# A change to a kernel

A Trainium2 kernel in Tile. Each change is traced through the code before it is run; then its result is given, and at the end why.

## The inputs

From the reference program:

~~~python
D_MODEL = 1024
BATCH = 1
SEQ = 1024
DEPTH = 2
N_MIXERS = 2
HG_HEADS = 8
HG_DK = D_MODEL // HG_HEADS
HG_DV = D_MODEL // HG_HEADS
HG_KDIM = HG_HEADS * HG_DK
HG_VDIM = HG_HEADS * HG_DV
HG_CHUNK = 64
N_HGRN = (DEPTH + 1) // 2
LRU_WIDTH = D_MODEL
LRU_BLOCKS = 4
LRU_BW = LRU_WIDTH // LRU_BLOCKS
CONV_WIDTH = 4
LRU_C = 8.0
N_LRU = DEPTH // 2
D_FF = ((8 * D_MODEL // 3 + 255) // 256) * 256
EPS = 1e-6
kernel_name = "hgrn2_rglru_interleaved_trunk"
_drawn_inputs = setup_inputs
def setup_inputs(seed: int = 0) -> dict:
    key = jax.random.key(seed)
    ks = jax.random.split(key, 24)
    f32 = jnp.float32
    D = D_MODEL
    def nrm(k, shape, fan_in):
        return jax.random.normal(k, shape, f32) * (fan_in ** -0.5)
    x = jax.random.normal(ks[0], (BATCH, SEQ, D), f32)
    norm_mix = 1.0 + 0.02 * jax.random.normal(ks[1], (DEPTH, D), f32)
    norm_ffn = 1.0 + 0.02 * jax.random.normal(ks[2], (DEPTH, D), f32)
    norm_final = 1.0 + 0.02 * jax.random.normal(ks[3], (D,), f32)
    hgrn_w_in = nrm(ks[4], (N_HGRN, D, 2 * HG_KDIM + 2 * HG_VDIM), D)
    hgrn_lb = 0.1 * jax.random.normal(ks[5], (N_HGRN + 1, HG_KDIM), f32)
    hgrn_norm = 1.0 + 0.02 * jax.random.normal(ks[6], (N_HGRN, HG_DV), f32)
    hgrn_w_out = nrm(ks[7], (N_HGRN, HG_VDIM, D), HG_VDIM)
    lru_w_in = nrm(ks[8], (N_LRU, D, 2 * LRU_WIDTH), D)
    lru_conv_w = nrm(ks[9], (N_LRU, CONV_WIDTH, LRU_WIDTH), CONV_WIDTH)
    lru_conv_b = 0.01 * jax.random.normal(ks[10], (N_LRU, LRU_WIDTH), f32)
    lru_wa = nrm(ks[11], (N_LRU, LRU_BLOCKS, LRU_BW, LRU_BW), LRU_BW)
    lru_ba = 0.01 * jax.random.normal(ks[12], (N_LRU, LRU_WIDTH), f32)
    lru_wx = nrm(ks[13], (N_LRU, LRU_BLOCKS, LRU_BW, LRU_BW), LRU_BW)
    lru_bx = 0.01 * jax.random.normal(ks[14], (N_LRU, LRU_WIDTH), f32)
    a0 = jax.random.uniform(ks[15], (N_LRU, LRU_WIDTH), f32, 0.9, 0.999)
    s = a0 ** (1.0 / LRU_C)
    lru_lambda = jnp.log(s) - jnp.log1p(-s)
    lru_w_out = nrm(ks[16], (N_LRU, LRU_WIDTH, D), LRU_WIDTH)
    ffn_w_in = nrm(ks[17], (DEPTH, D, 2 * D_FF), D)
    ffn_w_out = nrm(ks[18], (DEPTH, D_FF, D), D_FF)
    return {"x": x, "norm_mix": norm_mix, "norm_ffn": norm_ffn, "norm_final": norm_final,
            "hgrn_w_in": hgrn_w_in, "hgrn_lb": hgrn_lb, "hgrn_norm": hgrn_norm, "hgrn_w_out": hgrn_w_out,
            "lru_w_in": lru_w_in, "lru_conv_w": lru_conv_w, "lru_conv_b": lru_conv_b,
            "lru_wa": lru_wa, "lru_ba": lru_ba, "lru_wx": lru_wx, "lru_bx": lru_bx,
            "lru_lambda": lru_lambda, "lru_w_out": lru_w_out,
            "ffn_w_in": ffn_w_in, "ffn_w_out": ffn_w_out}
def setup_inputs(seed=0):
    import zlib
    import numpy as np
    out = dict(_drawn_inputs(seed))
    spreads = {}
    factors = {'norm_ffn': 2.933,
     'norm_final': 27.164,
     'hgrn_lb': 6.736,
     'hgrn_norm': 4.136,
     'lru_ba': 200.0,
     'lru_bx': 64.0,
     'lru_conv_b': 8.0,
     'lru_wa': 3.044}
    for name, (base, spread) in spreads.items():
        noise = np.random.default_rng([zlib.crc32(name.encode()), seed]).standard_normal(out[name].shape)
        drawn = base * np.exp(spread * noise) if base else spread * noise
        out[name] = __import__('jax').numpy.asarray(drawn.astype(out[name].dtype))
    for name, factor in factors.items():
        out[name] = (out[name] * factor).astype(out[name].dtype)
    return out
~~~

## The kernel

This version passes the check below.

~~~python
from contextlib import ExitStack
import concourse.bass as bass
import concourse.tile as tile
from concourse import mybir
from concourse.masks import make_identity
from concourse._compat import with_exitstack
F32 = mybir.dt.float32
F32R = mybir.dt.float32r
I32 = mybir.dt.int32
U8 = mybir.dt.uint8
AF = mybir.ActivationFunctionType
ALU = mybir.AluOpType
P = 128
H = 512
EPS = 1e-6
GELU_C = 0.7978845608028654
@with_exitstack
def tile_trunk(
    ctx: ExitStack,
    tc: tile.TileContext,
    x: bass.AP,
    norm_mix: bass.AP,
    norm_ffn: bass.AP,
    norm_final: bass.AP,
    hgrn_w_in: bass.AP,
    hgrn_lb: bass.AP,
    hgrn_norm: bass.AP,
    hgrn_w_out: bass.AP,
    lru_w_in: bass.AP,
    lru_conv_w: bass.AP,
    lru_conv_b: bass.AP,
    lru_wa: bass.AP,
    lru_ba: bass.AP,
    lru_wx: bass.AP,
    lru_bx: bass.AP,
    lru_lambda: bass.AP,
    lru_w_out: bass.AP,
    ffn_w_in: bass.AP,
    ffn_w_out: bass.AP,
    out: bass.AP,
    stop: int = 99,
):
    nc = tc.nc
    _, S, D = x.shape
    KT = D // P
    NHALF = S // H
    CPH = H // P
    DFF = ffn_w_out.shape[1]
    NH = hgrn_w_in.shape[2] // (4 * P)
    NB = lru_wa.shape[1]
    cp = ctx.enter_context(tc.tile_pool(name="const", bufs=1))
    sp = ctx.enter_context(tc.tile_pool(name="work", bufs=2))
    ps = ctx.enter_context(tc.tile_pool(name="psum", bufs=2, space=bass.MemoryType.PSUM))
    BUFS = {"C": 4, "F": 1, "hh": 4, "hl": 4, "raw": 3, "whi": 3, "wlo": 3}
    tt = nc.vector.tensor_tensor
    ts = nc.vector.tensor_scalar
    stt = nc.vector.scalar_tensor_tensor
    act = nc.scalar.activation
    mm = nc.tensor.matmul
    def t2k(tag, name, dtype=F32):
        return sp.tile([P, H], dtype, tag=tag, name=name, bufs=BUFS.get(tag, 2))
    def psb(tag, name):
        return ps.tile([P, H], F32, tag=tag, name=name, bufs={"mm": 4, "lv": 2, "sm": 2}[tag])
    ident = cp.tile([P, P], F32, name="ident")
    make_identity(nc, ident[:])
    ones = cp.tile([P, P], F32, name="ones")
    nc.vector.memset(ones[:], 1.0)
    identi = cp.tile([P, P], U8, name="identi")
    nc.vector.tensor_copy(identi[:], ident[:])
    masks = {}
    for m in (1, 2, 4, 8, 16, 32):
        mf = sp.tile([P, P], F32, tag="dg", name=f"mf{m}")
        nc.gpsimd.memset(mf[:], 0.0)
        v = mf[:].rearrange("p (b h m) -> p b h m", h=2, m=m)[:, :, 1, :]
        nc.gpsimd.memset(v, 1.0)
        nb = P // (2 * m)
        nc.gpsimd.affine_select(
            out=v, in_=v, pattern=[[-2 * m, nb], [0, m]], compare_op=ALU.is_ge, fill=0.0, base=0, channel_multiplier=1
        )
        nc.gpsimd.affine_select(
            out=v, in_=v, pattern=[[2 * m, nb], [0, m]], compare_op=ALU.is_ge, fill=0.0, base=m - 1, channel_multiplier=-1
        )
        mi = cp.tile([P, P], U8, name=f"mask{m}")
        nc.gpsimd.tensor_copy(mi[:], mf[:])
        masks[m] = mi
    xT = [cp.tile([P, S], F32, name=f"xT{d}") for d in range(KT)]
    for t in range(S // P):
        xr = sp.tile([P, D], F32, tag="raw", name=f"xr{t}", bufs=3)
        nc.sync.dma_start(xr[:], x[0, t * P : (t + 1) * P, :])
        for g in range(KT // 4):
            pt = psb("mm", f"ptx{t}_{g}")
            for i in range(4):
                d = 4 * g + i
                nc.tensor.transpose(pt[:, i * P : (i + 1) * P], xr[:, d * P : (d + 1) * P], ident[:])
            for i in range(4):
                d = 4 * g + i
                (nc.vector.tensor_copy if i % 2 else nc.scalar.copy)(
                    xT[d][:, t * P : (t + 1) * P], pt[:, i * P : (i + 1) * P]
                )
    vecs = [
        ("mix", norm_mix.rearrange("l (k p) -> (l k) p", p=P)),
        ("ffn", norm_ffn.rearrange("l (k p) -> (l k) p", p=P)),
        ("fin", norm_final.rearrange("(k p) -> k p", p=P)),
        ("lb", hgrn_lb.rearrange("l (k p) -> (l k) p", p=P)),
        ("hn", hgrn_norm.rearrange("l (k p) -> (l k) p", p=P)),
        ("cw", lru_conv_w.rearrange("j l (k p) -> (j l k) p", p=P)),
        ("cb", lru_conv_b.rearrange("l (k p) -> (l k) p", p=P)),
        ("ba", lru_ba.rearrange("l (k p) -> (l k) p", p=P)),
        ("bx", lru_bx.rearrange("l (k p) -> (l k) p", p=P)),
        ("lam", lru_lambda.rearrange("l (k p) -> (l k) p", p=P)),
    ]
    rows = cp.tile([P, P], F32, name="rows")
    nrows = sum(v.shape[0] for _, v in vecs)
    col = {}
    r0 = 0
    for name, v in vecs:
        nc.scalar.dma_start(rows[r0 : r0 + v.shape[0], :], v)
        col[name] = r0
        r0 += v.shape[0]
    prm_ps = psb("sm", "prm_ps")
    nc.tensor.transpose(prm_ps[:, :nrows], rows[:nrows, :], ident[:nrows, :nrows])
    prm = cp.tile([P, P], F32, name="prm")
    nc.vector.tensor_copy(prm[:, :nrows], prm_ps[:, :nrows])
    def pc(name, i):
        return prm[:, col[name] + i : col[name] + i + 1]
    def pcs(name, i, n):
        return prm[:, col[name] + i : col[name] + i + n]
    def small(name, n=KT):
        return cp.tile([P, n], F32, name=name)
    lbm, lb0, lb1, omlb = small("lbm"), small("lb0"), small("lb1"), small("omlb")
    tt(lbm[:], pcs("lb", 0, KT), pcs("lb", KT, KT), ALU.max)
    tt(lb0[:], pcs("lb", 0, KT), lbm[:], ALU.subtract)
    tt(lb1[:], pcs("lb", KT, KT), lbm[:], ALU.subtract)
    act(lb0[:], lb0[:], AF.Exp)
    act(lb1[:], lb1[:], AF.Exp)
    tt(lb0[:], lb0[:], lb1[:], ALU.add)
    nc.vector.reciprocal(lb0[:], lb0[:])
    tt(omlb[:], lb1[:], lb0[:], ALU.mult)
    sw, sden, ssq, sser = small("sw"), small("sden"), small("ssq"), small("sser")
    nhz, ncz = small("nhz"), small("ncz")
    lam = pcs("lam", 0, KT)
    act(sw[:], lam, AF.Abs)
    act(sw[:], sw[:], AF.Exp, scale=-1.0)
    ts(sden[:], sw[:], 2.0, None, ALU.add)
    nc.vector.reciprocal(sden[:], sden[:])
    tt(sw[:], sw[:], sden[:], ALU.mult)
    tt(ssq[:], sw[:], sw[:], ALU.mult)
    ts(sser[:], ssq[:], 1.0 / 17, 1.0 / 15, ALU.mult, ALU.add)
    for n in (13, 11, 9, 7, 5, 3, 1):
        tt(sser[:], sser[:], ssq[:], ALU.mult)
        ts(sser[:], sser[:], 1.0 / n, None, ALU.add)
    tt(sser[:], sser[:], sw[:], ALU.mult)
    ts(sw[:], lam, -1.0, 0.0, ALU.mult, ALU.max)
    stt(sw[:], sser[:], 2.0, sw[:], ALU.mult, ALU.add)
    ts(nhz[:], sw[:], 4.0, None, ALU.mult)
    ts(ncz[:], sw[:], -8.0, None, ALU.mult)
    def split_w(name, src, shape):
        raw = sp.tile(shape, F32, tag="raw", name=f"raw_{name}", bufs=3)
        nc.sync.dma_start(raw[:], src)
        hi = sp.tile(shape, F32R, tag="whi", name=f"whi_{name}", bufs=3)
        lo = sp.tile(shape, F32R, tag="wlo", name=f"wlo_{name}", bufs=3)
        act(hi[:], raw[:], AF.Copy)
        tt(lo[:], raw[:], hi[:], ALU.subtract)
        return hi, lo
    def w_cols(name, w, c0):
        return split_w(name, w[:, c0 : c0 + P].rearrange("(k p) f -> p k f", p=P), [P, KT, P])
    def w_row(name, w, r):
        return split_w(name, w[r : r + P, :], [P, D])
    def gemm(pt, ops):
        n = len(ops)
        for i, ((wh, wl), (xh, xl)) in enumerate(ops):
            mm(pt, wh, xh, start=(i == 0), stop=False)
            mm(pt, wh, xl, start=False, stop=False)
            mm(pt, wl, xh, start=False, stop=(i == n - 1))
    def rsqrt(name, src, scale, n):
        m = sp.tile([P, n], F32, tag="rs_m", name=f"rm_{name}")
        ts(m[:], src, scale, EPS, ALU.mult, ALU.add)
        yi = sp.tile([P, n], I32, tag="rs_i", name=f"ri_{name}")
        ts(yi[:], m[:].bitcast(I32), -0.5, 1597463007.0, ALU.mult, ALU.add)
        y = yi[:].bitcast(F32)
        for it in range(3):
            a = sp.tile([P, n], F32, tag="rs_a", name=f"ra_{name}_{it}")
            yn = sp.tile([P, n], F32, tag="rs_y", name=f"ry_{name}_{it}")
            tt(a[:], y, y, ALU.mult)
            stt(a[:], a[:], -0.5, m[:], ALU.mult, ALU.mult)
            stt(yn[:], a[:], 1.5, y, ALU.add, ALU.mult)
            y = yn[:]
        return y
    def norm_stats(name, half):
        cs = slice(half * H, (half + 1) * H)
        acc = t2k("F", f"acc_{name}")
        act(acc[:], xT[0][:, cs], AF.Square)
        for d in range(1, KT):
            sq = t2k("A", f"sq_{name}_{d}")
            act(sq[:], xT[d][:, cs], AF.Square)
            tt(acc[:], acc[:], sq[:], ALU.add)
        st = psb("sm", f"st_{name}")
        for i in range(CPH):
            mm(st[:, i : i + 1], acc[:, i * P : (i + 1) * P], ones[:, 0:1], start=True, stop=True)
        return rsqrt(name, st[:, :CPH], 1.0 / D, CPH)
    hcur = {}
    def norm_half(name, wname, wi, half):
        if half == 0:
            hcur["h"] = [sp.tile([P, S], F32R, tag="hnh", name=f"hnh_{name}_{d}", bufs=KT) for d in range(KT)]
            hcur["l"] = [sp.tile([P, S], F32R, tag="hnl", name=f"hnl_{name}_{d}", bufs=KT) for d in range(KT)]
        cs = slice(half * H, (half + 1) * H)
        rs = norm_stats(f"{name}{half}", half)
        bc = psb("sm", f"bc_{name}{half}")
        for i in range(CPH):
            dg = sp.tile([P, P], F32, tag="dg", name=f"dg_{name}{half}_{i}")
            ts(dg[:], ident[:], rs[:, i : i + 1], None, ALU.mult)
            mm(bc[:, i * P : (i + 1) * P], ones[:], dg[:], start=True, stop=True)
        for d in range(KT):
            hn = t2k("B", f"hn_{name}{half}_{d}")
            stt(hn[:], xT[d][:, cs], pc(wname, wi * KT + d), bc[:], ALU.mult, ALU.mult)
            hi, lo = hcur["h"][d][:, cs], hcur["l"][d][:, cs]
            act(hi, hn[:], AF.Copy)
            tt(lo, hn[:], hi, ALU.subtract)
    def hn_ops(ws, half):
        cs = slice(half * H, (half + 1) * H)
        wh, wl = ws
        return [((wh[:, k, :], wl[:, k, :]), (hcur["h"][k][:, cs], hcur["l"][k][:, cs])) for k in range(KT)]
    def out_proj(name, ws, hs, last, after_half=None):
        order = [(d, hf) for hf in range(NHALF) for d in range(KT)] if last else [
            (d, hf) for d in range(KT) for hf in range(NHALF)
        ]
        for d, hf in order:
            po = psb("lv" if not last else "mm", f"po_{name}_{d}_{hf}")
            ds = slice(d * P, (d + 1) * P)
            gemm(po[:], [((w[0][:, ds], w[1][:, ds]), (h[hf][0][:], h[hf][1][:])) for w, h in zip(ws, hs)])
            xs = xT[d][:, hf * H : (hf + 1) * H]
            tt(xs, xs, po[:], ALU.add)
            if last and d == KT - 1 and after_half is not None:
                after_half(hf)
    def split_h(name, src):
        hi = t2k("hh", f"hh_{name}", F32R)
        lo = t2k("hl", f"hl_{name}", F32R)
        act(hi[:], src, AF.Copy)
        tt(lo[:], src, hi[:], ALU.subtract)
        return hi, lo
    def hgrn(after_half):
        w_in, w_out = hgrn_w_in[0], hgrn_w_out[0]
        KD = NH * P
        ats = [cp.tile([P, CPH, P], F32, name=f"at{i}") for i in range(2)]
        for a in ats:
            nc.gpsimd.memset(a[:], 0.0)
        n_at = [0]
        def core(h, half, hd, qt, ft, kt, gt, vt, S0):
            nm = f"{h}_{half}"
            ct = lambda a, c: a[:, c * P : (c + 1) * P]
            at = ats[n_at[0] % 2]
            n_at[0] += 1
            atf = at[:].rearrange("p c t -> p (c t)")
            lv = psb("lv", f"lv0_{nm}")
            for c in range(CPH):
                mm(ct(lv, c), ct(kt, c), ct(qt, c), start=True, stop=True)
            nc.vector.copy_predicated(
                at[:], identi[:].unsqueeze(1).to_broadcast([P, CPH, P]), lv[:].rearrange("p (c t) -> p c t", t=P)
            )
            qp = t2k("D", f"qp_{nm}")
            tt(qp[:], qt[:], ft[:], ALU.mult)
            Tt = t2k("F", f"T_{nm}")
            T, off, m = ft[:], 0, 1
            while m < P:
                lv = psb("lv", f"lv{m}_{nm}")
                if m < 64:
                    for c in range(CPH):
                        mm(ct(lv, c), ct(kt, c), ct(qp, c), start=True, stop=True)
                    nb = P // (2 * m)
                    sel = lambda a: a.rearrange("p c (b h m) -> p c b h m", h=2, m=m)[:, :, :, 1, :]
                    mk = masks[m][:].rearrange("p (b h m) -> p b h m", h=2, m=m)[:, :, 1, :]
                    if m == 1:
                        sq = lambda a: a.rearrange("p c b m -> p c (b m)")
                        mk = mk.rearrange("p b m -> p (b m)").unsqueeze(1).to_broadcast([P, CPH, 64])
                        nc.vector.copy_predicated(
                            at[:].rearrange("p c (b h) -> p c b h", h=2)[:, :, :, 1],
                            mk,
                            lv[:].rearrange("p (c b h) -> p c b h", h=2, c=CPH)[:, :, :, 1],
                        )
                    else:
                        for c in range(CPH):
                            nc.vector.copy_predicated(
                                sel(at[:])[:, c], mk, sel(lv[:].rearrange("p (c t) -> p c t", t=P))[:, c]
                            )
                else:
                    for c in range(CPH):
                        mm(
                            lv[0:64, c * 64 : (c + 1) * 64],
                            kt[:, c * P : c * P + 64],
                            qp[:, c * P + 64 : (c + 1) * P],
                            start=True,
                            stop=True,
                        )
                    nc.vector.tensor_copy(at[0:64, :, 64:P], lv[0:64, : CPH * 64].rearrange("p (c t) -> p c t", t=64))
                n2 = H // (2 * m)
                Tv = T.rearrange("p (n h) -> p n h", h=2)
                qv = qp[:].rearrange("p (n h m) -> p n h m", h=2, m=m)[:, :, 1, :]
                kv = kt[:].rearrange("p (n h m) -> p n h m", h=2, m=m)[:, :, 0, :]
                tt(qv, qv, Tv[:, :, 0:1].to_broadcast([P, n2, m]), ALU.mult)
                tt(kv, kv, Tv[:, :, 1:2].to_broadcast([P, n2, m]), ALU.mult)
                Tn = Tt[:, off : off + n2]
                off += n2
                tt(Tn, Tv[:, :, 0], Tv[:, :, 1], ALU.mult)
                T, m = Tn, 2 * m
            pk = psb("sm", f"pk_{nm}")
            for c in range(CPH):
                nc.tensor.transpose(ct(pk, c), ct(kt, c), ident[:])
            kT = t2k("H", f"kT_{nm}")
            act(kT[:], pk[:], AF.Copy)
            pu = psb("sm", f"pu_{nm}")
            po = psb("mm", f"po_{nm}")
            vs = lambda c: vt[:, c, hd * P : (hd + 1) * P]
            for c in range(CPH):
                mm(ct(pu, c), ct(kT, c), vs(c), start=True, stop=True)
            for c in range(CPH):
                first = half == 0 and c == 0
                mm(ct(po, c), at[:, c, :], vs(c), start=True, stop=first)
                if not first:
                    mm(ct(po, c), ct(qp, c), S0[:], start=False, stop=True)
                if half == NHALF - 1 and c == CPH - 1:
                    continue
                S1 = sp.tile([P, P], F32, tag="S", name=f"S_{nm}_{c}", bufs=3)
                if first:
                    nc.vector.tensor_copy(S1[:], ct(pu, c))
                else:
                    stt(S1[:], S0[:], T[:, c : c + 1], ct(pu, c), ALU.mult, ALU.add)
                S0 = S1
            sq = t2k("A", f"osq_{nm}")
            act(sq[:], po[:], AF.Square)
            ss = sp.tile([P, CPH], F32, tag="ss", name=f"ss_{nm}")
            nc.vector.tensor_reduce(
                ss[:], sq[:].rearrange("p (c v) -> p c v", v=P), mybir.AxisListType.X, ALU.add
            )
            rs = rsqrt(f"o{nm}", ss[:], 1.0 / P, CPH)
            on = t2k("I", f"on_{nm}")
            for c in range(CPH):
                ts(ct(on, c), ct(po, c), rs[:, c : c + 1], None, ALU.mult)
            pt = psb("sm", f"pt_{nm}")
            for c in range(CPH):
                nc.tensor.transpose(ct(pt, c), ct(on, c), ident[:])
            og = t2k("B", f"og_{nm}")
            stt(og[:], pt[:], pc("hn", 0), gt[:], ALU.mult, ALU.mult)
            return split_h(f"o{nm}", og[:]), S0
        def silu_from(tag, name, pt):
            sg = t2k("A", f"sg_{name}")
            act(sg[:], pt[:], AF.Sigmoid)
            o = t2k(tag, f"sl_{name}")
            tt(o[:], sg[:], pt[:], ALU.mult)
            return o
        for hp in range(NH // 2):
            c0 = 2 * KD + hp * 2 * P
            wv = []
            for kk in range(2):
                src = w_in[kk * H : (kk + 1) * H, c0 : c0 + 2 * P].rearrange("(k p) f -> p k f", p=P)
                wv.append(split_w(f"v{hp}_{kk}", src, [P, KT // 2, 2 * P]))
            vts = []
            for half in range(NHALF):
                vt = sp.tile([P, CPH, 2 * P], F32, tag="vt", name=f"vt_{hp}_{half}")
                for c2 in range(CPH // 2):
                    pv = psb("mm", f"pv_{hp}_{half}_{c2}")
                    for cc in range(2):
                        t0 = half * H + (2 * c2 + cc) * P
                        gemm(
                            pv[:, cc * 2 * P : (cc + 1) * 2 * P],
                            [
                                (
                                    (hcur["h"][k][:, t0 : t0 + P], hcur["l"][k][:, t0 : t0 + P]),
                                    (wv[k // 4][0][:, k % 4, :], wv[k // 4][1][:, k % 4, :]),
                                )
                                for k in range(KT)
                            ],
                        )
                    act(vt[:, 2 * c2 : 2 * c2 + 2, :], pv[:].rearrange("p (c f) -> p c f", c=2), AF.Copy)
                vts.append(vt)
            hs = []
            for hd in range(2):
                h = 2 * hp + hd
                wf = w_cols(f"f{h}", w_in, KD + h * P)
                wq = w_cols(f"q{h}", w_in, h * P)
                wg = w_cols(f"g{h}", w_in, 3 * KD + h * P)
                S0 = None
                hh = []
                for half in range(NHALF):
                    nm = f"{h}_{half}"
                    pf = psb("mm", f"pf_{nm}")
                    gemm(pf[:], hn_ops(wf, half))
                    kt = t2k("C", f"k_{nm}")
                    ft = t2k("E", f"f_{nm}")
                    act(kt[:], pf[:], AF.Sigmoid, scale=-1.0)
                    ts(kt[:], kt[:], omlb[:, h : h + 1], None, ALU.mult)
                    ts(ft[:], kt[:], -1.0, 1.0, ALU.mult, ALU.add)
                    pq = psb("mm", f"pq_{nm}")
                    gemm(pq[:], hn_ops(wq, half))
                    qt = silu_from("B", f"q{nm}", pq)
                    pg = psb("mm", f"pg_{nm}")
                    gemm(pg[:], hn_ops(wg, half))
                    gt = silu_from("G", f"g{nm}", pg)
                    o, S0 = core(h, half, hd, qt, ft, kt, gt, vts[half], S0)
                    hh.append(o)
                hs.append(hh)
            ws = [w_row(f"ho{hp}_{i}", w_out, (2 * hp + i) * P) for i in range(2)]
            last = hp == NH // 2 - 1
            out_proj(f"h{hp}", ws, hs, last, after_half)
    def lru(after_half):
        w_in, w_out = lru_w_in[0], lru_w_out[0]
        W = lru_wa.shape[1] * lru_wa.shape[2]
        TB = lru_wa.shape[2] // P
        for n in range(NB):
            ucs, uch = [], []
            for i in range(TB):
                c = n * TB + i
                wu = w_cols(f"u{c}", w_in, W + c * P)
                uc_halves, ucs_halves = [], []
                prev = None
                for half in range(NHALF):
                    nm = f"{c}_{half}"
                    pu = psb("mm", f"pu_{nm}")
                    gemm(pu[:], hn_ops(wu, half))
                    up = sp.tile([P, H + 3], F32, tag="vt", name=f"up_{nm}")
                    if prev is None:
                        nc.vector.memset(up[:, 0:3], 0.0)
                    else:
                        nc.vector.tensor_copy(up[:, 0:3], prev[:, H : H + 3])
                    act(up[:, 3 : H + 3], pu[:], AF.Copy)
                    prev = up
                    uc = t2k("C", f"uc_{nm}")
                    ts(uc[:], up[:, 0:H], pc("cw", c), pc("cb", c), ALU.mult, ALU.add)
                    for tap in range(1, 4):
                        stt(uc[:], up[:, tap : tap + H], pc("cw", tap * KT + c), uc[:], ALU.mult, ALU.add)
                    uc_halves.append(uc)
                    ucs_halves.append(split_h(f"uc{nm}", uc[:]))
                ucs.append(uc_halves)
                uch.append(ucs_halves)
            hs = []
            wab = []
            for gname, w in (("a", lru_wa[0]), ("x", lru_wx[0])):
                wab.append(
                    split_w(f"{gname}{n}", w[n].rearrange("(k p) f -> p k f", p=P), [P, TB, TB * P])
                )
            for i in range(TB):
                c = n * TB + i
                wy = w_cols(f"y{c}", w_in, c * P)
                state = None
                hh = []
                for half in range(NHALF):
                    nm = f"{c}_{half}"
                    gates = []
                    for gi, bname in enumerate(("ba", "bx")):
                        pg = psb("lv", f"pg{gi}_{nm}")
                        wh, wl = wab[gi]
                        sl = slice(i * P, (i + 1) * P)
                        gemm(
                            pg[:],
                            [((wh[:, k, sl], wl[:, k, sl]), (uch[k][half][0][:], uch[k][half][1][:])) for k in range(TB)],
                        )
                        g = t2k("A" if gi else "E", f"gt{gi}_{nm}")
                        act(g[:], pg[:], AF.Sigmoid, bias=pc(bname, c))
                        gates.append(g)
                    r, ig = gates
                    py = psb("mm", f"py_{nm}")
                    gemm(py[:], hn_ops(wy, half))
                    y2 = t2k("G", f"y2_{nm}")
                    act(y2[:], py[:], AF.Square)
                    ts(y2[:], y2[:], 0.044715, 1.0, ALU.mult, ALU.add)
                    tt(y2[:], y2[:], py[:], ALU.mult)
                    act(y2[:], y2[:], AF.Tanh, scale=GELU_C)
                    stt(y2[:], y2[:], 1.0, py[:], ALU.add, ALU.mult)
                    th = t2k("D", f"th_{nm}")
                    act(th[:], r[:], AF.Tanh, scale=nhz[:, c : c + 1])
                    act(r[:], r[:], AF.Exp, scale=ncz[:, c : c + 1])
                    stt(th[:], r[:], 1.0, th[:], ALU.add, ALU.mult)
                    a = t2k("F", f"a_{nm}")
                    ts(a[:], th[:], -1.0, 1.0, ALU.mult, ALU.add)
                    stt(th[:], a[:], 1.0, th[:], ALU.add, ALU.mult)
                    act(th[:], th[:], AF.Sqrt)
                    tt(ig[:], ig[:], ucs[i][half][:], ALU.mult)
                    tt(th[:], th[:], ig[:], ALU.mult)
                    hsn = t2k("H", f"hs_{nm}")
                    nc.vector.tensor_tensor_scan(
                        hsn[:], a[:], th[:], 0.0 if state is None else state[:, H - 1 : H], ALU.mult, ALU.add
                    )
                    state = hsn
                    my = t2k("I", f"my_{nm}")
                    stt(my[:], hsn[:], 0.5, y2[:], ALU.mult, ALU.mult)
                    hh.append(split_h(f"my{nm}", my[:]))
                hs.append(hh)
            ws = [w_row(f"lo{n}_{i}", w_out, (n * TB + i) * P) for i in range(TB)]
            out_proj(f"l{n}", ws, hs, n == NB - 1, after_half)
    def ffn(l, after_half):
        w_in, w_out = ffn_w_in[l], ffn_w_out[l]
        G = 2
        NG = DFF // (G * P)
        for g in range(NG):
            hs = []
            for i in range(G):
                f = g * G + i
                wg = w_cols(f"fg{l}_{f}", w_in, f * P)
                wu = w_cols(f"fu{l}_{f}", w_in, DFF + f * P)
                hh = []
                for half in range(NHALF):
                    nm = f"{l}_{f}_{half}"
                    pg = psb("mm", f"pfg_{nm}")
                    gemm(pg[:], hn_ops(wg, half))
                    pu = psb("mm", f"pfu_{nm}")
                    gemm(pu[:], hn_ops(wu, half))
                    sl = t2k("A", f"fsl_{nm}")
                    act(sl[:], pg[:], AF.Silu)
                    hv = t2k("B", f"fh_{nm}")
                    tt(hv[:], sl[:], pu[:], ALU.mult)
                    hh.append(split_h(f"f{nm}", hv[:]))
                hs.append(hh)
            ws = [w_row(f"fo{l}_{g}_{i}", w_out, (g * G + i) * P) for i in range(G)]
            out_proj(f"f{l}_{g}", ws, hs, g == NG - 1, after_half)
    def final_half(half):
        cs = slice(half * H, (half + 1) * H)
        rs = norm_stats(f"fin{half}", half)
        xw = []
        for d in range(KT):
            ts(xT[d][:, cs], xT[d][:, cs], pc("fin", d), None, ALU.mult)
        for i in range(CPH):
            t0 = half * H + i * P
            ot = sp.tile([P, D], F32, tag="raw", name=f"ot{half}_{i}", bufs=3)
            for g in range(KT // 4):
                pt = psb("mm", f"ptf{half}_{i}_{g}")
                for j in range(4):
                    nc.tensor.transpose(pt[:, j * P : (j + 1) * P], xT[4 * g + j][:, t0 : t0 + P], ident[:])
                if g % 2:
                    ts(ot[:, g * H : (g + 1) * H], pt[:], rs[:, i : i + 1], None, ALU.mult)
                else:
                    act(ot[:, g * H : (g + 1) * H], pt[:], AF.Copy, scale=rs[:, i : i + 1])
            nc.sync.dma_start(out[0, t0 : t0 + P, :], ot[:])
    def dump():
        for d in range(KT):
            nc.sync.dma_start(out[0, d * P : (d + 1) * P, :], xT[d][:])
    for half in range(NHALF):
        norm_half("n0", "mix", 0, half)
    phases = [
        (hgrn, lambda hf: norm_half("n1", "ffn", 0, hf)),
        (lambda ah: ffn(0, ah), lambda hf: norm_half("n2", "mix", 1, hf)),
        (lru, lambda hf: norm_half("n3", "ffn", 1, hf)),
        (lambda ah: ffn(1, ah), final_half),
    ]
    for i, (ph, ah) in enumerate(phases):
        if i == stop:
            dump()
            return
        ph(ah if i + 1 != stop else None)
_INS = [
    "x", "norm_mix", "norm_ffn", "norm_final", "hgrn_w_in", "hgrn_lb", "hgrn_norm", "hgrn_w_out",
    "lru_w_in", "lru_conv_w", "lru_conv_b", "lru_wa", "lru_ba", "lru_wx", "lru_bx", "lru_lambda",
    "lru_w_out", "ffn_w_in", "ffn_w_out",
]
_OUTS = [((1, 1024, 1024), "float32")]
def kernel(**inputs):
    import numpy as _np
    import concourse.bacc as _bacc
    import concourse.tile as _tile
    from concourse import mybir as _mybir
    from concourse.bass_utils import run_bass_kernel_spmd as _run
    nc = _bacc.Bacc("TRN2", target_bir_lowering=False, num_devices=1)
    arrays, args = {}, []
    for name in _INS:
        a = _np.ascontiguousarray(inputs[name])
        arrays[f"in_{name}_dram"] = a
        args.append(nc.dram_tensor(f"in_{name}_dram", a.shape, _mybir.dt.from_np(a.dtype), kind="ExternalInput").ap())
    for i, (shape, dtype) in enumerate(_OUTS):
        dt = _mybir.dt.from_np(_np.dtype(dtype))
        args.append(nc.dram_tensor(f"out_{i}_dram", shape, dt, kind="ExternalOutput").ap())
    with _tile.TileContext(nc) as tc:
        tile_trunk(tc, *args)
    r = _run(nc, [arrays], core_ids=[0])
    return r.results[0]["out_0_dram"]
~~~

## The check

Each version is built for the chip and then run in the instruction-level simulator with its race detector on. The run must end, and the outputs must be finite and agree with the reference within bounds. A version can fail by a data race, a semaphore race, a deadlock, NaN or inf, wrong values, a read of memory that it has not written, or a refusal by the build. The simulator fills memory that was never written with NaN and refuses most reads of bytes that still belong to an earlier tile. Tile gives a tile its slot at its first write; tiles of one tag take their slots in the order in which the code first writes them, while other ready work may be reordered; a deadlock over slots is found when the kernel is built.

## Change 1, to the kernel above

~~~diff
--- before.py
+++ after.py
@@ -14,6 +14,7 @@
 H = 512
 EPS = 1e-6
 GELU_C = 0.7978845608028654
+GAP = 1900.0
 @with_exitstack
 def tile_trunk(
     ctx: ExitStack,
@@ -65,8 +66,8 @@
     make_identity(nc, ident[:])
     ones = cp.tile([P, P], F32, name="ones")
     nc.vector.memset(ones[:], 1.0)
-    identi = cp.tile([P, P], U8, name="identi")
-    nc.vector.tensor_copy(identi[:], ident[:])
+    identi = cp.tile([P, CPH, P], U8, name="identi")
+    nc.vector.tensor_copy(identi[:], ident[:].unsqueeze(1).to_broadcast([P, CPH, P]))
     masks = {}
     for m in (1, 2, 4, 8, 16, 32):
         mf = sp.tile([P, P], F32, tag="dg", name=f"mf{m}")
@@ -80,8 +81,8 @@
         nc.gpsimd.affine_select(
             out=v, in_=v, pattern=[[2 * m, nb], [0, m]], compare_op=ALU.is_ge, fill=0.0, base=m - 1, channel_multiplier=-1
         )
-        mi = cp.tile([P, P], U8, name=f"mask{m}")
-        nc.gpsimd.tensor_copy(mi[:], mf[:])
+        mi = cp.tile([P, CPH, P], U8, name=f"mask{m}")
+        nc.vector.tensor_copy(mi[:], mf[:].unsqueeze(1).to_broadcast([P, CPH, P]))
         masks[m] = mi
     xT = [cp.tile([P, S], F32, name=f"xT{d}") for d in range(KT)]
     for t in range(S // P):
@@ -109,7 +110,7 @@
         ("bx", lru_bx.rearrange("l (k p) -> (l k) p", p=P)),
         ("lam", lru_lambda.rearrange("l (k p) -> (l k) p", p=P)),
     ]
-    rows = cp.tile([P, P], F32, name="rows")
+    rows = sp.tile([P, P], F32, tag="dg", name="rows")
     nrows = sum(v.shape[0] for _, v in vecs)
     col = {}
     r0 = 0
@@ -166,12 +167,21 @@
         return split_w(name, w[:, c0 : c0 + P].rearrange("(k p) f -> p k f", p=P), [P, KT, P])
     def w_row(name, w, r):
         return split_w(name, w[r : r + P, :], [P, D])
+    def pe(ins):
+        return tc.keep_in_program_order(ins)
     def gemm(pt, ops):
         n = len(ops)
         for i, ((wh, wl), (xh, xl)) in enumerate(ops):
             mm(pt, wh, xh, start=(i == 0), stop=False)
             mm(pt, wh, xl, start=False, stop=False)
             mm(pt, wl, xh, start=False, stop=(i == n - 1))
+    def gemm_gen(pt, ops):
+        n = len(ops)
+        for i, ((wh, wl), (xh, xl)) in enumerate(ops):
+            pe(mm(pt, wh, xh, start=(i == 0), stop=False))
+            pe(mm(pt, wh, xl, start=False, stop=False))
+            pe(mm(pt, wl, xh, start=False, stop=(i == n - 1)))
+            yield
     def rsqrt(name, src, scale, n):
         m = sp.tile([P, n], F32, tag="rs_m", name=f"rm_{name}")
         ts(m[:], src, scale, EPS, ALU.mult, ALU.add)
@@ -245,86 +255,82 @@
         for a in ats:
             nc.gpsimd.memset(a[:], 0.0)
         n_at = [0]
-        def core(h, half, hd, qt, ft, kt, gt, vt, S0):
+        state = {}
+        def core(h, half, hd, qt, ft, kt, gt, vt, sink):
             nm = f"{h}_{half}"
             ct = lambda a, c: a[:, c * P : (c + 1) * P]
             at = ats[n_at[0] % 2]
             n_at[0] += 1
-            atf = at[:].rearrange("p c t -> p (c t)")
             lv = psb("lv", f"lv0_{nm}")
             for c in range(CPH):
-                mm(ct(lv, c), ct(kt, c), ct(qt, c), start=True, stop=True)
-            nc.vector.copy_predicated(
-                at[:], identi[:].unsqueeze(1).to_broadcast([P, CPH, P]), lv[:].rearrange("p (c t) -> p c t", t=P)
-            )
+                pe(mm(ct(lv, c), ct(kt, c), ct(qt, c), start=True, stop=True))
+            nc.vector.copy_predicated(at[:], identi[:], lv[:].rearrange("p (c t) -> p c t", t=P))
             qp = t2k("D", f"qp_{nm}")
             tt(qp[:], qt[:], ft[:], ALU.mult)
+            yield
             Tt = t2k("F", f"T_{nm}")
             T, off, m = ft[:], 0, 1
             while m < P:
                 lv = psb("lv", f"lv{m}_{nm}")
                 if m < 64:
                     for c in range(CPH):
-                        mm(ct(lv, c), ct(kt, c), ct(qp, c), start=True, stop=True)
-                    nb = P // (2 * m)
-                    sel = lambda a: a.rearrange("p c (b h m) -> p c b h m", h=2, m=m)[:, :, :, 1, :]
-                    mk = masks[m][:].rearrange("p (b h m) -> p b h m", h=2, m=m)[:, :, 1, :]
+                        pe(mm(ct(lv, c), ct(kt, c), ct(qp, c), start=True, stop=True))
                     if m == 1:
-                        sq = lambda a: a.rearrange("p c b m -> p c (b m)")
-                        mk = mk.rearrange("p b m -> p (b m)").unsqueeze(1).to_broadcast([P, CPH, 64])
-                        nc.vector.copy_predicated(
-                            at[:].rearrange("p c (b h) -> p c b h", h=2)[:, :, :, 1],
-                            mk,
-                            lv[:].rearrange("p (c b h) -> p c b h", h=2, c=CPH)[:, :, :, 1],
-                        )
+                        sel = lambda a: a.rearrange("p (b h) -> p b h", h=2)[:, :, 1]
                     else:
-                        for c in range(CPH):
-                            nc.vector.copy_predicated(
-                                sel(at[:])[:, c], mk, sel(lv[:].rearrange("p (c t) -> p c t", t=P))[:, c]
-                            )
+                        sel = lambda a: a.rearrange("p (b h m) -> p b h m", h=2, m=m)[:, :, 1, :]
+                    flat = lambda a: a[:].rearrange("p c t -> p (c t)")
+                    nc.vector.copy_predicated(sel(flat(at)), sel(flat(masks[m])), sel(lv[:]))
                 else:
                     for c in range(CPH):
-                        mm(
-                            lv[0:64, c * 64 : (c + 1) * 64],
-                            kt[:, c * P : c * P + 64],
-                            qp[:, c * P + 64 : (c + 1) * P],
-                            start=True,
-                            stop=True,
+                        pe(
+                            mm(
+                                lv[0:64, c * 64 : (c + 1) * 64],
+                                kt[:, c * P : c * P + 64],
+                                qp[:, c * P + 64 : (c + 1) * P],
+                                start=True,
+                                stop=True,
+                            )
                         )
-                    nc.vector.tensor_copy(at[0:64, :, 64:P], lv[0:64, : CPH * 64].rearrange("p (c t) -> p c t", t=64))
+                    nc.scalar.copy(at[0:64, :, 64:P], lv[0:64, : CPH * 64].rearrange("p (c t) -> p c t", t=64))
                 n2 = H // (2 * m)
                 Tv = T.rearrange("p (n h) -> p n h", h=2)
                 qv = qp[:].rearrange("p (n h m) -> p n h m", h=2, m=m)[:, :, 1, :]
                 kv = kt[:].rearrange("p (n h m) -> p n h m", h=2, m=m)[:, :, 0, :]
+                tt(kv, kv, Tv[:, :, 1:2].to_broadcast([P, n2, m]), ALU.mult)
                 tt(qv, qv, Tv[:, :, 0:1].to_broadcast([P, n2, m]), ALU.mult)
-                tt(kv, kv, Tv[:, :, 1:2].to_broadcast([P, n2, m]), ALU.mult)
                 Tn = Tt[:, off : off + n2]
                 off += n2
                 tt(Tn, Tv[:, :, 0], Tv[:, :, 1], ALU.mult)
                 T, m = Tn, 2 * m
+                yield
             pk = psb("sm", f"pk_{nm}")
             for c in range(CPH):
-                nc.tensor.transpose(ct(pk, c), ct(kt, c), ident[:])
+                pe(nc.tensor.transpose(ct(pk, c), ct(kt, c), ident[:]))
             kT = t2k("H", f"kT_{nm}")
             act(kT[:], pk[:], AF.Copy)
+            yield
             pu = psb("sm", f"pu_{nm}")
-            po = psb("mm", f"po_{nm}")
             vs = lambda c: vt[:, c, hd * P : (hd + 1) * P]
+            Ss = [state.get(h)]
             for c in range(CPH):
-                mm(ct(pu, c), ct(kT, c), vs(c), start=True, stop=True)
+                pe(mm(ct(pu, c), ct(kT, c), vs(c), start=True, stop=True))
             for c in range(CPH):
-                first = half == 0 and c == 0
-                mm(ct(po, c), at[:, c, :], vs(c), start=True, stop=first)
-                if not first:
-                    mm(ct(po, c), ct(qp, c), S0[:], start=False, stop=True)
                 if half == NHALF - 1 and c == CPH - 1:
                     continue
-                S1 = sp.tile([P, P], F32, tag="S", name=f"S_{nm}_{c}", bufs=3)
-                if first:
+                S1 = sp.tile([P, P], F32, tag="S", name=f"S_{nm}_{c}", bufs=6)
+                if Ss[-1] is None:
                     nc.vector.tensor_copy(S1[:], ct(pu, c))
                 else:
-                    stt(S1[:], S0[:], T[:, c : c + 1], ct(pu, c), ALU.mult, ALU.add)
-                S0 = S1
+                    stt(S1[:], Ss[-1][:], T[:, c : c + 1], ct(pu, c), ALU.mult, ALU.add)
+                Ss.append(S1)
+            state[h] = Ss[-1]
+            yield
+            po = psb("mm", f"po_{nm}")
+            for c in range(CPH):
+                pe(mm(ct(po, c), at[:, c, :], vs(c), start=True, stop=Ss[c] is None))
+                if Ss[c] is not None:
+                    pe(mm(ct(po, c), ct(qp, c), Ss[c][:], start=False, stop=True))
             sq = t2k("A", f"osq_{nm}")
             act(sq[:], po[:], AF.Square)
             ss = sp.tile([P, CPH], F32, tag="ss", name=f"ss_{nm}")
@@ -333,21 +339,47 @@
             )
             rs = rsqrt(f"o{nm}", ss[:], 1.0 / P, CPH)
             on = t2k("I", f"on_{nm}")
-            for c in range(CPH):
-                ts(ct(on, c), ct(po, c), rs[:, c : c + 1], None, ALU.mult)
+            tt(
+                on[:].rearrange("p (c v) -> p c v", v=P),
+                po[:].rearrange("p (c v) -> p c v", v=P),
+                rs.unsqueeze(2).to_broadcast([P, CPH, P]),
+                ALU.mult,
+            )
+            yield
+            yield
             pt = psb("sm", f"pt_{nm}")
             for c in range(CPH):
-                nc.tensor.transpose(ct(pt, c), ct(on, c), ident[:])
+                pe(nc.tensor.transpose(ct(pt, c), ct(on, c), ident[:]))
             og = t2k("B", f"og_{nm}")
             stt(og[:], pt[:], pc("hn", 0), gt[:], ALU.mult, ALU.mult)
-            return split_h(f"o{nm}", og[:]), S0
+            sink[half] = split_h(f"o{nm}", og[:])
+            yield
         def silu_from(tag, name, pt):
             sg = t2k("A", f"sg_{name}")
             act(sg[:], pt[:], AF.Sigmoid)
             o = t2k(tag, f"sl_{name}")
             tt(o[:], sg[:], pt[:], ALU.mult)
             return o
-        for hp in range(NH // 2):
+        cores = []
+        clock = [0.0, 0.0]
+        def tick(ns):
+            clock[0] += ns
+            while cores and clock[0] - clock[1] >= GAP:
+                clock[1] = clock[0]
+                try:
+                    next(cores[0])
+                except StopIteration:
+                    cores.pop(0)
+        def drain(n=0):
+            while len(cores) > n:
+                try:
+                    next(cores[0])
+                except StopIteration:
+                    cores.pop(0)
+        def gemm_t(pt, ops, ns):
+            for _ in gemm_gen(pt, ops):
+                tick(ns)
+        def values(hp):
             c0 = 2 * KD + hp * 2 * P
             wv = []
             for kk in range(2):
@@ -360,7 +392,7 @@
                     pv = psb("mm", f"pv_{hp}_{half}_{c2}")
                     for cc in range(2):
                         t0 = half * H + (2 * c2 + cc) * P
-                        gemm(
+                        gemm_t(
                             pv[:, cc * 2 * P : (cc + 1) * 2 * P],
                             [
                                 (
@@ -369,38 +401,71 @@
                                 )
                                 for k in range(KT)
                             ],
+                            327,
                         )
                     act(vt[:, 2 * c2 : 2 * c2 + 2, :], pv[:].rearrange("p (c f) -> p c f", c=2), AF.Copy)
                 vts.append(vt)
-            hs = []
+            return vts
+        def unit(h, half, hd, ws, vt, sink):
+            wf, wq, wg = ws
+            nm = f"{h}_{half}"
+            pf = psb("mm", f"pf_{nm}")
+            gemm_t(pf[:], hn_ops(wf, half), 648)
+            kt = t2k("C", f"k_{nm}")
+            ft = t2k("E", f"f_{nm}")
+            act(kt[:], pf[:], AF.Sigmoid, scale=-1.0)
+            ts(kt[:], kt[:], omlb[:, h : h + 1], None, ALU.mult)
+            ts(ft[:], kt[:], -1.0, 1.0, ALU.mult, ALU.add)
+            pq = psb("mm", f"pq_{nm}")
+            gemm_t(pq[:], hn_ops(wq, half), 648)
+            qt = silu_from("B", f"q{nm}", pq)
+            pg = psb("mm", f"pg_{nm}")
+            gemm_t(pg[:], hn_ops(wg, half), 648)
+            gt = silu_from("G", f"g{nm}", pg)
+            cores.append(core(h, half, hd, qt, ft, kt, gt, vt, sink))
+        def out_heads(name, heads, sinks, last):
+            ws = [w_row(f"ho{h}", w_out, h * P) for h in heads]
+            order = [(d, hf) for hf in range(NHALF) for d in range(KT)] if last else [
+                (d, hf) for d in range(KT) for hf in range(NHALF)
+            ]
+            for d, hf in order:
+                if last:
+                    while cores and hf not in sinks[-1]:
+                        drain(len(cores) - 1)
+                po = psb("mm", f"ho_{name}_{d}_{hf}")
+                ds = slice(d * P, (d + 1) * P)
+                gemm_t(
+                    po[:],
+                    [
+                        ((w[0][:, ds], w[1][:, ds]), (s[hf][0][:], s[hf][1][:]))
+                        for w, s in zip(ws, sinks)
+                    ],
+                    648,
+                )
+                xs = xT[d][:, hf * H : (hf + 1) * H]
+                tt(xs, xs, po[:], ALU.add)
+                if last and d == KT - 1 and after_half is not None:
+                    after_half(hf)
+        todo = []
+        for hp in range(NH // 2):
+            vts = values(hp)
             for hd in range(2):
                 h = 2 * hp + hd
-                wf = w_cols(f"f{h}", w_in, KD + h * P)
-                wq = w_cols(f"q{h}", w_in, h * P)
-                wg = w_cols(f"g{h}", w_in, 3 * KD + h * P)
-                S0 = None
-                hh = []
+                ws = [w_cols(f"{n}{h}", w_in, c0 + h * P) for n, c0 in (("f", KD), ("q", 0), ("g", 3 * KD))]
+                sink = {}
                 for half in range(NHALF):
-                    nm = f"{h}_{half}"
-                    pf = psb("mm", f"pf_{nm}")
-                    gemm(pf[:], hn_ops(wf, half))
-                    kt = t2k("C", f"k_{nm}")
-                    ft = t2k("E", f"f_{nm}")
-                    act(kt[:], pf[:], AF.Sigmoid, scale=-1.0)
-                    ts(kt[:], kt[:], omlb[:, h : h + 1], None, ALU.mult)
-                    ts(ft[:], kt[:], -1.0, 1.0, ALU.mult, ALU.add)
-                    pq = psb("mm", f"pq_{nm}")
-                    gemm(pq[:], hn_ops(wq, half))
-                    qt = silu_from("B", f"q{nm}", pq)
-                    pg = psb("mm", f"pg_{nm}")
-                    gemm(pg[:], hn_ops(wg, half))
-                    gt = silu_from("G", f"g{nm}", pg)
-                    o, S0 = core(h, half, hd, qt, ft, kt, gt, vts[half], S0)
-                    hh.append(o)
-                hs.append(hh)
-            ws = [w_row(f"ho{hp}_{i}", w_out, (2 * hp + i) * P) for i in range(2)]
-            last = hp == NH // 2 - 1
-            out_proj(f"h{hp}", ws, hs, last, after_half)
+                    unit(h, half, hd, ws, vts[half], sink)
+                todo.append((h, sink))
+                if hd == 0 and len(todo) == 3:
+                    while not (0 in todo[1][1] and 1 in todo[1][1]):
+                        drain(len(cores) - 1)
+                    (a, sa), (b, sb) = todo[:2]
+                    out_heads(f"{hp}", [a, b], [sa, sb], False)
+                    todo = todo[2:]
+        (a, sa), (b, sb) = todo
+        out_heads("a", [a], [sa], False)
+        out_heads("b", [b], [sb], True)
+        drain()
     def lru(after_half):
         w_in, w_out = lru_w_in[0], lru_w_out[0]
         W = lru_wa.shape[1] * lru_wa.shape[2]
~~~

### Trace

1. The diff, in order.
   - `GAP = 1900.0` is a pacing constant.
   - `identi` and the six masks grow from [128,128] to [128,4,128] U8. The mask copy moves from GpSimd to Vector.
   - `rows` moves from the const pool to tag "dg".
   - `pe` and `gemm_gen` wrap matmuls in `tc.keep_in_program_order` and yield after each k.
   - `core` becomes a generator. It uses one `copy_predicated` per level, swaps the kv/qv order, moves the level-64 copy to Scalar, gives "S" 6 buffers, and normalises with one broadcast `tt`.
   - `tick`, `drain` and `gemm_t` advance the generators. `values`, `unit` and `out_heads` restructure the loop; po of the output projection is in tag "mm".

2. Does SBUF still fit?
   - Const bytes per partition: ident 512, ones 512, identi 512, masks 3072, xT 32768, prm 512, ten small vectors 320, ats 4096. The sum is 42304.
   - Work: raw/whi/wlo 36864, hnh/hnl 65536, vt 8192, C 8192, F 2048, seven two-buffer tags (A, B, D, E, G, H, I) 28672, hh/hl 16384, dg 1024, rsqrt tags 256, S 3072, ss 64. The sum is 170304.
   - The total is 212608. The Trainium skill's SBUF page gives about 208 KiB usable, which is 212992. It fits by a few hundred bytes at most. PSUM stays at 4+2+2 = 8 banks.

3. Are the wider predicated copies right? For m=1, `sel(flat(at))` takes every odd column of 512, giving [128,256], and mask and lv take the same selection. For m=2 to 32, 512/(2m) blocks by m give 256 elements on all three operands. P is a multiple of 2m, so blocks never straddle a chunk. The mask is U8 in SBUF and lv is F32 in PSUM, one PSUM input on Vector. Shapes agree.

4. Does the kv/qv swap alter values? Each line writes a different tile and reads `Tv`, which neither writes. The product into `Tn` comes after both. Nothing changes.

5. Is `rows` in "dg" safe? It follows mf1 to mf32, which are finished with by the mask copies. Its reader, the `prm_ps` transpose, precedes the first dg_ tile. Rows beyond `nrows` are not read, because the transpose takes `rows[:nrows, :]`.

6. How many `next` calls does one core need?
   - Step 1 ends after `qp`. Steps 2 to 8 are m = 1, 2, 4, 8, 16, 32, 64. Step 9 is pk/kT. Step 10 is pu, which reads vt. Step 11 is po, which reads vt again. Step 12 does nothing. Step 13 writes og and the sink. Step 14 is StopIteration.
   - `tick` sets `clock[1] = clock[0]` before each `next`, so a due tick buys one step, and StopIteration costs one as well.

7. What pace do ticks give? At 648, three ticks make 1944, so a unit of 24 ticks buys 8 steps. At 327, six ticks make 1962.

8. The first trips, with u0 to u3 being (h0,half0), (h0,half1), (h1,half0), (h1,half1).
   - values(0) and u0 find `cores` empty; no step is taken.
   - During u1, steps fall at ticks 1, 4, ..., 22, so u0 reaches step 8.
   - During u2, eight more: u0 takes 9 to 13 and its stop, and u1 takes 1 and 2.
   - During u3, u1 takes 3 to 10. Two ticks of 648 (1296) are left over.
   - `todo` holds two entries, so no `drain` runs here.

9. values(1) has 2 halves × 2 c2 × 2 cc × 8 k = 64 ticks of 327. The first step is at tick 2 (1296 + 654 = 1950), then at 8, 14, ..., 62, which makes 11. u1 takes 11, 12, 13 and its stop. u2 takes 1 to 7. The total so far is 35, and u2's step 11 would be number 14 + 14 + 11 = 39.

10. Which vt slots are free in values(1)? `vt = sp.tile([P, CPH, 2 * P], F32, tag="vt", ...)` names no bufs, so it has the pool's 2. values(0) filled both, with vt_0_0 and vt_0_1.
    - vt_0_0 is `vts[0]` for u0 and u2; u2 reads it through `vs(c)` in steps 10 and 11, and it stands at step 7.
    - vt_0_1 serves u1 and u3; u3 has not started.
    - So the first writes of vt_1_0 and vt_1_1, `act(vt[:, 2 * c2 : 2 * c2 + 2, :], pv[:]...)`, must wait for instructions emitted later.

11. Can reordering rescue this? A later core step may run early only if nothing it needs sits behind the wait. The four pv tiles, pv_1_0_0, pv_1_0_1, pv_1_1_0 and pv_1_1_1, are tag "mm" with 4 buffers. Each keeps its bank until its `act` into vt runs. The pv_1_0 pair waits on vt_0_0 and the pv_1_1 pair on vt_0_1. Earlier mm tiles can drain: po of u1 is read by its square and normalise, and pg of u3 is released once og of u1 frees a "G" slot. So all four banks end up under pv tiles.

12. What is next in "mm"? After values(1), the loop calls `unit(2, 0, ...)`, whose `pf = psb("mm", ...)` is the fifth claimant. po of u2 is emitted later, after pf's first matmul. Tiles of one tag are first written in code order, so the cycle is:
    - pf_2_0 needs a bank from a pv;
    - pv_1_0_* needs vt_1_0 to get a slot;
    - that slot needs vt_0_0's last readers, u2's `mm(ct(po, c), at[:, c, :], vs(c), ...)`;
    - those need po_1_0 to hold an mm bank, which in tag order comes after pf_2_0.

    The tag order alone closes the cycle. If `pe` pins matmul order, as its name says, u2's steps 8 onward also sit behind pf.

13. Could `drain` break the loop? The drain on `todo[1][1]` requires `len(todo) == 3`, reached only after both units of h=2, too late in code. The final `drain()` is later still. Nothing between values(0) and unit(2, 0) forces cores forward.

14. Remaining places. Is the recurrent state ordered? The half-1 core runs after the half-0 core in the list, and `state[h]` is set in step 10 before any later core reads it. `Ss[c]` indexes the state entering chunk c, with None only for the first. Values look sound. The definition of `keep_in_program_order` is not printed, and the finding does not rest on it.

15. Weighing: arithmetic, masks and space hold. The fault met first is the vt/mm cycle at the second head pair. It needs no particular timing, since step counts are fixed when the code is traced; being a slot cycle, it should be found while the kernel is built. The forecast is a deadlock.

Verdict before the run: it deadlocks (chance of passing: 6 in 100).

### Result

The version deadlocked.

~~~text
DeadlockException: Deadlock detected!
Tile T_1_1_1890 (needed by I-1899, InstTensorTensor from kernel.py::304) is waiting for a slot of tag 'F' of pool 'work' (bufs=1); all of that tag's slots are held by T_1_0_1539.
Tile vt_1_0_1386 (needed by I-1481, InstActivation from kernel.py::406) is waiting for a slot of tag 'vt' of pool 'work' (bufs=2); all of that tag's slots are held by vt_0_0_558, vt_0_1_659.
Tile pf_2_0_1714 (needed by I-1715, InstMatmult from kernel.py::181) is waiting for a slot of tag 'mm' of pool 'psum' (bufs=4); all of that tag's slots are held by pv_1_0_0_1387, pv_1_0_1_1482, pv_1_1_0_1551, pv_1_1_1_1619.
Tile whi_ho0_2100 (needed by I-2102, InstActivation from kernel.py::163) is waiting for a slot of tag 'whi' of pool 'work' (bufs=3); all of that tag's slots are held by whi_f2_1698, whi_g2_1710, whi_q2_1704.
Tile raw_q3_2369 (needed by I-2370, InstDMACopy from kernel.py::160) is waiting for a slot of tag 'raw' of pool 'work' (bufs=3); all of that tag's slots are held by raw_f3_2363, raw_ho0_2098, raw_ho1_2104.
If the tiles on a line above must be live at the same time, raise bufs= for their tag or give some of them another tag.
  line 634, in kernel: with _tile.TileContext(nc) as tc:
~~~

## Trying a fix

Step 12 found this cycle: pf_2_0 lacks one of four mm banks, pv_1_0_0 to pv_1_1_1 hold them, and vt_1_0 waits on vt_0_0 and vt_0_1. Draining before values supplies the reads. The first after_half hides the same slip in F and sm.

~~~diff
--- before.py
+++ after.py
@@ -446,7 +446,9 @@
                 tt(xs, xs, po[:], ALU.add)
                 if last and d == KT - 1 and after_half is not None:
+                    drain()
                     after_half(hf)
         todo = []
         for hp in range(NH // 2):
+            drain()
             vts = values(hp)
             for hd in range(2):
~~~

Every old vt read now precedes its replacement. Before the first after_half, draining the last core, otherwise at step 3, keeps acc from waiting on T while pk queues behind st. No space is added. The main risk is out_heads: step 13 of a new core asks for a fifth hh tile while four are held, but the remaining projection matmuls do not need that core's result, so the wait should clear. Chance of passing: 82 in 100.

The patched version passed the check.

The run confirms that draining before `values(hp)` cures the fault for the check; the patched version was not run on a chip. The `drain()` before `after_half(hf)` was not tested alone, so the F and sm cycle it guards against is not proven. The patch adds more order than needed: a drain through each core's po step would free the old vt tiles. It gives up pacing cores under later value projections. The second drain only moves the rest of the last core ahead of the first `after_half`: the loop `while cores and hf not in sinks[-1]` would drain that core before the first half-1 projection anyway.

## Why change 1 failed

The rule is the check's: tiles of one tag are first written in the order in which the code writes them, and a slot is freed only after its old tile's last reader. A cycle arises when that reader needs a slot that cannot come to it until the waiting tile is written. Before the change, `core` was an ordinary function, called inline and finished before the next head pair's value projection.

On a chip. The build stops while the instructions are being ordered, so no program exists and nothing reaches a chip.

The trace in hindsight. The forecast was right. Step 12 decided it, resting on the counts of steps 9 to 11. Recounted, the paces hold: 24 ticks of 648 give 8 steps in a unit with a core waiting, 64 ticks of 327 give 11, and 35 steps put the third core at its seventh. Step 12's "If `pe` pins matmul order" rested on an unprinted method, and the cycle did not need it. The pass of the patched version bears out step 15's judgement that arithmetic, masks and space hold; the added drains change none of them.

To carry over. When inline work becomes a paced generator, count how many steps have been emitted when the next tile of a full tag is first written, and check that its old slot's last readers do not need a slot, of any tag, that cannot come to them until that tile is written.
